# A change to a kernel

A Trainium2 kernel in raw Bass. Each change is traced through the code before it is run; then its result is given, and at the end why.

## The inputs

From the reference program:

~~~python
D_MODEL = 1024
BATCH = 1
SEQ = 256
DEPTH = 2
GRID_W = 64
CTX_LEN = 256
N_MIXERS = 2
EXPAND = 2
D_INNER = EXPAND * D_MODEL
HG_HEAD_DIM = 128
HG_HEADS = D_INNER // HG_HEAD_DIM
HG_CHUNK = 32
N_HG_LAYERS = (DEPTH + 1) // 2
MLA_NOPE_DIM = 128
MLA_ROPE_DIM = 64
MLA_V_DIM = 128
MLA_HEADS = D_INNER // MLA_V_DIM
MLA_Q_RANK = D_MODEL // 4
MLA_KV_RANK = D_MODEL // 8
MLA_SCALE = (MLA_NOPE_DIM + MLA_ROPE_DIM) ** -0.5
N_MLA_LAYERS = DEPTH // 2
ROPE_THETA = 10000.0
ROPE_AXIS_DIM = MLA_ROPE_DIM // 2
Q_BLOCK = 128
NORM_EPS = 1e-6
N_Q_HEADS = 8
N_KV_HEADS = 2
HEAD_DIM = 64
Q_PER_KV = N_Q_HEADS // N_KV_HEADS
ATTN_WIDTH = N_Q_HEADS * HEAD_DIM
KV_WIDTH = N_KV_HEADS * HEAD_DIM
WINDOW = 128
BLOCK = 128
ROPE_BASE = 10000.0
POOL_GROUPS = 4
POOL_GROUP_DIM = 64
POOL_WIDTH = POOL_GROUPS * POOL_GROUP_DIM
POOL_WINDOWS = (2, 4, 8, 16)
FOURIER_GROUPS = 4
FOURIER_GROUP_DIM = 64
FOURIER_WIDTH = FOURIER_GROUPS * FOURIER_GROUP_DIM
N_BRANCHES = 3
D_FF = 2816
def setup_inputs(seed=0):
    out = dict(first_inputs(seed))
    for name, value in second_inputs(seed + 1).items():
        if name != "x":
            out[name + "_2"] = value
    return out
def setup_inputs(seed=0):
    import zlib
    import numpy as np
    out = dict(_drawn_inputs(seed))
    spreads = {}
    factors = {'mla_qa_norm': 2.774,
     'ctx_2': 4.292,
     'norm_mix_2': 8.0,
     'norm_ffn_2': 8.0,
     'attn_sink_2': 8.0,
     'pool_scale_2': 8.0}
    for name, (base, spread) in spreads.items():
        noise = np.random.default_rng([zlib.crc32(name.encode()), seed]).standard_normal(out[name].shape)
        drawn = base * np.exp(spread * noise) if base else spread * noise
        out[name] = __import__('jax').numpy.asarray(drawn.astype(out[name].dtype))
    for name, factor in factors.items():
        out[name] = (out[name] * factor).astype(out[name].dtype)
    return out
~~~

## The kernel

This version passes the check below. Parts that the changes do not touch are left out, as marked.

~~~python
import concourse.bass as bass
from concourse import mybir
from contextlib import ExitStack, contextmanager
import numpy as np
D = 1024
KT = D // 128
CTX = 256
LAT = 256
T = CTX + LAT
NG = T // 128
EPS = 1e-6
HG_HEADS = 16
# ... lines 13 to 21 left out
ATT_SCALE = float(64) ** -0.5
# ... lines 23 to 31 left out
def raised(n):
    return n + 1
# ... lines 34 to 41 left out
    def link(self, ins):
        self.mark(ins)
        self.settle()
    @contextmanager
    def loop(self, first, end, per):
        base = self.n
        with self.eng.Fori(first, end) as i:
            self.n = base + (i - first) * per
            yield i
            if self.max_of(self.n) != base + (end - 1 - first) * per + per:
                raise ValueError(f"a turn links {self.max_of(self.n) - base - (end - 1 - first) * per} steps")
        self.n = base + (end - first) * per
# ... lines 54 to 94 left out
def build(nc, w, const, out):
    F32, I32 = mybir.dt.float32, mybir.dt.int32
    ALU, ACT, AX = mybir.AluOpType, mybir.ActivationFunctionType, mybir.AxisListType.X
    V, S, PE = nc.vector, nc.scalar, nc.tensor
    ctx = ExitStack()
    with ctx:
# ... lines 101 to 104 left out
        ps = ctx.enter_context(nc.psum_tensor("ps", [128, 8, 512], F32))[:, :, :]
        STAT = 7
        def view(ap, *dims, at=0):
            return bass.AP(ap.tensor, ap.offset + at, [list(ap.ap[0])] + [list(d) for d in dims])
# ... lines 109 to 111 left out
        ident = sb("ident", 128)
# ... lines 113 to 124 left out
        sink = sb("sink", 16)
        ARENA = 29100
        arena = sb("arena", ARENA)
# ... lines 128 to 135 left out
        at = Place()
        x_in = at(4 * D).rearrange("p (g d) -> p g d", g=4)
        v_in = [at(128) for _ in range(6)]
        at = Place()
# ... lines 140 to 156 left out
        at = Place()
# ... lines 158 to 167 left out
        vm = [a.rearrange("p (g c) -> p g c", g=NG) for a in (at(NG * 256), sqm[:, 0:NG * 256])]
        Pm = at(4 * T).rearrange("p (b t) -> p b t", b=4)
        PTm = at(2 * NG * LAT).rearrange("p (h g q) -> p h g q", h=2, g=NG)
        stm = at(32).rearrange("p (b n) -> p b n", b=4)
        mla_end = at.at
        at = Place()
        brT = at(8 * T).rearrange("p (k t) -> p k t", k=8)
        yT = at(8 * T).rearrange("p (k t) -> p k t", k=8)
        q_raw = yT[:, 0:4, :]
        kb = at(T)
        k_rot = at(LAT)
# ... lines 179 to 196 stand in the diff
        poolw = at(512).rearrange("p (l a t) -> p l a t", l=2, a=2)
        pooled = at(2 * T).rearrange("p (b t) -> p b t", b=2)
        gts = at(3 * T).rearrange("p (b t) -> p b t", b=3)
        brg = at(3 * T).rearrange("p (b t) -> p b t", b=3)
        ctx2_in = view(pooled, (D, 2), (1, D))
        at = Place()
# ... lines 203 to 225 left out
        mp_full, mp_act_kept, mp_dve_kept, rot_full, z_signed, z_kept = (
            sem("mp_full"), sem("mp_act_kept"), sem("mp_dve_kept"), sem("rot_full"), sem("z_signed"), sem("z_kept"))
        s_full, s_max, s_exp, p_ready, pt_full, pt_kept, pv_full, pv_kept = (
            sem("s_full"), sem("s_max"), sem("s_exp"), sem("p_ready"), sem("pt_full"), sem("pt_kept"), sem("pv_full"),
            sem("pv_kept"))
        in_full, in_act_kept, in_dve_kept, qj_ready, k_turned = (
            sem("in_full"), sem("in_act_kept"), sem("in_dve_kept"), sem("qj_ready"), sem("k_turned"))
        br_full, br_act_kept, br_dve_kept = sem("br_full"), sem("br_act_kept"), sem("br_dve_kept")
# ... lines 234 to 259 left out
        def norm_scalar(act, name, src, sq, n, between=lambda: None):
# ... lines 261 to 317 left out
        def modulate_scalar(act, name, shift, halves):
            act.wait_ge(coef_ready, h_no[name] + 1)
            for k in range(8):
                act.wait_ge(normed, sq_base[name] + k + 1)
                for c in halves:
                    cols = slice(c * 256, c * 256 + 256)
                    S.activation(hT[:, k, cols], hT[:, k, cols], ACT.Identity, scale=coef[:, k, c:c + 1],
                                 bias=shift[:, k, c:c + 1]).then_inc(h_ready, 1)
# ... lines 326 to 440 left out
        def comb(buf, h, u=None):
# ... lines 442 to 507 left out
        LV = (3, 4)
        KTB = (2, 5)
        STB = (3, 4, 2)
        OB = (6, 7)
# ... lines 512 to 582 left out
        def outer_tensor(pe, name, src, n, kts, freed, freed_base, ready, done=()):
            def turn(t, reused):
                for j in range(4):
# ... lines 586 to 590 left out
                    k0 = 0 if reused or j >= len(done) else done[j]
# ... lines 592 to 599 left out
        def wait_strip(eng, name, j, t):
            s = ring.stages[name]
            eng.wait_ge(strips_used, t * s["slots"] + (s["first"] + j + 1))
# ... lines 603 to 663 left out
        def mla_pairs_tensor(pe):
# ... lines 665 to 667 left out
            def pair(p, j, t, more):
# ... lines 669 to 674 left out
                for c in C_ORDER:
                    hd, qg = divmod(c, 2)
                    PE.matmul(ps[:, c, :], qpe[hd * 64:hd * 64 + 64, qg * 128:qg * 128 + 128],
                              kpe[hd * 64:hd * 64 + 64, :], start=False, stop=True).then_inc(s_full, 1)
                if more:
                    mla_project_tensor(pe, p + 1, 1 - j, t + j)
                for n, c in enumerate(C_ORDER):
                    if n == 2 and more:
                        mla_rotate_tensor(pe, p + 1)
                    pe.wait_ge(p_ready, p * 4 + n + 1)
                    if n < 2:
                        pe.wait_ge(s_exp, p * 4 + (2, 4)[n])
                    else:
                        pe.wait_ge(pt_kept, raised(p * 4 + n - 1))
# ... lines 689 to 691 left out
                    mm.then_inc(pt_full, 1)
                if more:
                    pe.wait_ge(mp_act_kept, p * 3 + 4)
                for hd in range(2):
                    pe.wait_ge(pt_kept, raised(p * 4 + hd + 3))
                    for g in range(NG):
                        mm = PE.matmul(ps[:, 4, hd * 256:hd * 256 + 256], vm[j][:, g, hd * 128:hd * 128 + 128],
                                       PTm[:, hd, g, :], start=g == 0, stop=g == NG - 1)
                mm.then_inc(pv_full, 1)
            with pe.Fori(0, PAIRS // 2 - 1) as t:
                for j in range(2):
                    pair(t * 2 + j, j, t, True)
# ... lines 704 to 711 stand in the diff
            n, groups = T - c0, range(2 * l, NG)
            name = f"in{l}"
            ring.wait_loaded(pe, name, 0, 0)
            wj = strip(name, 0, 8)
# ... lines 716 to 718 left out
            mm.then_inc(in_full, 1)
            for g in range(NG):
# ... lines 721 to 725 left out
            for j in range(4):
# ... lines 727 to 729 left out
                for k in range(8):
                    mm = PE.matmul(ps[:, 2 + j, 0:n], wj[:, k, (j % 2) * 128:(j % 2) * 128 + 128], hT[:, k, c0:T],
                                   start=k == 0, stop=k == 7)
                if j % 2:
# ... lines 734 to 744 stand in the diff
                        mm = PE.matmul(ps[:, first_bank + n_g // 2, (n_g % 2) * 256:(n_g % 2) * 256 + 256],
# ... lines 746 to 834 stand in the diff
                        if m == 0:
                            ring.wait_loaded(pe, name, j, t)
                        if j == 0:
                            pe.wait_ge(gates_ready, raised(t * 6 + (3 * m + 24 * l)))
                        wj = strip(name, j, 8)
                        for k in range(8):
                            mm = PE.matmul(ps[:, j, 0:n], wj[:, k, m * 128:m * 128 + 128], hT[:, k, c0:T], start=k == 0, stop=k == 7)
                        if m == 0:
                            mm.then_inc(mg_full, 1)
                        else:
# ... lines 845 to 850 stand in the diff
                        for k in range(k0, k1):
                            mm = PE.matmul(ps[:, 3 + j, 0:n], wj[:, k, m * 128:m * 128 + 128], brT[:, k, c0:T],
                                           start=k == k0, stop=k == k1 - 1)
                        if j < 2 or m == 0:
                            mm.then_inc(mg_full, 1)
                strip_used(mm)
        def wait_merge(eng, l, t, m, bank):
            if m == 1 and bank in (0, 1, 2, 5):
                wait_strip(eng, f"merge{l}", min(bank, 3), t)
            else:
                eng.wait_ge(mg_full, t * 8 + (32 * l + (4 if m else 1) + bank))
        def out_tensor(pe, l):
            n, c0 = T - CTX * l, CTX * l
            pe.wait_ge(gates_ready, raised(24 * l + 24))
            for j in range(4):
                ring.wait_loaded(pe, f"out{l}", j, 0)
                wj = strip(f"out{l}", j, 8)
                for m in range(2):
                    for k in range(8):
                        if j == 0 and m == 0:
                            pe.wait_ge(y_ready, raised(8 * l + k + 1))
# ... lines 872 to 876 left out
        def up_tensor(pe, l):
            n, c0 = T - CTX * l, CTX * l
# ... lines 879 to 897 left out
        def _(pe):
# ... lines 899 to 901 left out
            for n, rows in enumerate(VROWS):
                bank, col = (6, at_) if n < 5 else (7, 0)
# ... lines 904 to 937 left out
            for idx in range(10):
                hg_core_after(pe, PAIRS - 1, idx)
                for j, k in early[4 * idx:4 * idx + 4]:
                    if k == 0:
                        ring.wait_loaded(pe, "hg_out", j, 0)
                    if j == 0 and k == 0:
                        pe.wait_ge(o_ready, raised(EARLY))
                    PE.matmul(ps[:, j, :], strip("hg_out", j, 16)[:, k, :], oz[:, k, :], start=k == 0, stop=False)
            def o_heads(k):
                if k >= EARLY:
                    pe.wait_ge(o_ready, raised(k + 1))
# ... lines 949 to 953 left out
            pe.wait_ge(pv_kept, raised(8))
            pe.wait_ge(ctx2_loaded, 16)
            for k in range(KT):
                for g in range(2):
                    mm = PE.transpose(ps[:, 4 + k // 2, (k % 2) * 256 + g * 128:(k % 2) * 256 + g * 128 + 128],
                                      ctx2_in[:, g, k * 128:k * 128 + 128], ident)
# ... lines 960 to 962 left out
            pe.wait_ge(x_copied, KT + 4)
            norm_tensor(pe, "mla_post", lambda k: ozm[:, k, :], ones, LAT)
            for l in range(2):
# ... lines 966 to 972 stand in the diff
                norm_tensor(pe, f"ffn{l}", lambda k: hT[:, k, 0:n], ones, n)
                up_tensor(pe, l)
                pe.wait_ge(conv_ready, FT * (l + 1))
                outer_tensor(pe, f"down{l}", lambda k: hid[:, k, 0:n], n, FT, x_added, XB[f"down{l}"],
                             lambda k: pe.wait_ge(hid_ready, raised(FT * l + k + 1)))
            norm_tensor(pe, "final", lambda k: hT[:, k, 0:LAT], ones, LAT)
            pe.wait_ge(h_ready, FINAL_READY)
            for k in range(KT):
                for g in range(2):
                    mm = PE.transpose(ps[:, k // 2, (k % 2) * 256 + g * 128:(k % 2) * 256 + g * 128 + 128],
                                      hT[:, k, g * 128:g * 128 + 128], ident)
                if k % 2:
                    mm.then_inc(o_turned, 1)
        def hg_project_scalar(act, i, idx):
            wait_projected(act, i, idx)
            bank = ps[:, idx % 2, :]
            m = idx % 2
            first_turn = isinstance(i, int) and i == 0
            if idx < 4:
# ... lines 992 to 996 left out
                S.activation(k_st[:, d, m * T:m * T + T], bank, ACT.Sigmoid, scale=-1.0).then_inc(act_freed, 1)
# ... lines 998 to 1034 left out
        def mla_scalar(act):
# ... lines 1036 to 1050 left out
            def pair(p, more):
                for n, c in enumerate(C_ORDER):
                    if n == 2 and more:
                        query_keep(p + 1)
                    act.wait_ge(s_max, p * 4 + n + 1)
                    S.activation(Pm[:, c, :], ps[:, c, :], ACT.Exp, scale=MLA_SCALE, bias=stm[:, c, 1:2],
                                 accum_out=stm[:, c, 2:3]).then_inc(s_exp, 1)
                if more:
                    keys_keep(p + 1)
                for n, c in enumerate(C_ORDER):
                    hd, qg = divmod(c, 2)
                    act.wait_ge(pt_full, p * 4 + n + 1)
                    S.activation(PTm[:, hd, :, qg * 128:qg * 128 + 128],
                                 ps[:, 2 + n % 2, :].rearrange("p (g q) -> p g q", g=NG), ACT.Copy).then_inc(pt_kept, 1)
# ... lines 1065 to 1071 left out
        def in_scalar(act, l):
            b = base(l)
            c0 = CTX * l
            act.wait_ge(in_full, b["full"] + 1)
            S.activation(kb, ps[:, 0, :], ACT.Copy).then_inc(in_act_kept, 1)
            for j in range(4):
                if j % 2:
                    wait_strip(act, f"in{l}", 1 + j // 2, 0)
                else:
                    act.wait_ge(in_full, b["full"] + 2 + j // 2)
# ... lines 1082 to 1127 stand in the diff
                for m in range(2):
                    act.wait_ge(mg_read, raised(t * 2 + (m + 8 * l)))
                    for j in range(3):
                        wait_merge(act, l, t, m, j)
                        S.activation(gts[:, j, 0:n], ps[:, j, 0:n], ACT.Sigmoid).then_inc(gates_ready, 1)
        def up_scalar(act, l):
            n = T - CTX * l
            def tap(k, f, part):
                return vecs[:, bass.ds(f + (CONV + (l * 3 + k) * 44 + part * FT), 1)]
            with act.Fori(0, FT // 2) as t:
                for j in range(2):
                    f = t * 2 + j
                    wait_strip(act, f"up{l}", j, t)
                    if j == 0:
                        act.wait_ge(hid_ready, raised(f + FT * l))
                    for part in range(2):
                        S.activation(acc[:, 2 * j + part, 0:n], ps[:, 2 * j + part, 0:n], ACT.Identity,
                                     scale=tap(1, f, part)).then_inc(tap_ready, 1)
                for j in range(2):
                    f = t * 2 + j
                    act.wait_ge(conv_ready, f + (FT * l + 1))
                    S.activation(sgf[:, j, 0:n], acc[:, 2 * j + 1, 0:n], ACT.Sigmoid).then_inc(sf_ready, 1)
        @block.scalar
        def _(act):
# ... lines 1152 to 1194 left out
            for l in range(2):
                n, c0 = T - CTX * l, CTX * l
# ... lines 1197 to 1225 left out
        def hg_scores_vector(dve, st, i, term):
            src = [ps[:, LV[b], :].rearrange("p (u t) -> p u t", u=4) for b in range(2)]
            dst = [A_w[:, 4 * b:4 * b + 4, :] for b in range(2)]
# ... lines 1229 to 1247 left out
        def hg_states_vector(dve, st, i):
            for s in range(3):
                dve.wait_ge(st_full, i * 3 + s + 1)
                for hd in range(2):
                    for d in range(2):
                        src = ps[:, STB[s], (hd * 2 + d) * 128:(hd * 2 + d) * 128 + 128]
                        dst = St[:, d, hd, s, :]
                        if s == 0:
                            ins = V.tensor_copy(dst, src)
                        else:
                            tot = Tw[:, d * PC + (hd * 4 + CHAIN[d][s]) * 128:][:, 0:1]
                            ins = V.scalar_tensor_tensor(dst, St[:, d, hd, s - 1, :], tot, src, ALU.mult, ALU.add)
# ... lines 1260 to 1263 left out
        def hg_gate_vector(dve, i, idx):
# ... lines 1265 to 1267 left out
            bank = ps[:, idx % 2, :]
# ... lines 1269 to 1282 left out
        def post_vector(dve, st, name, gate, gain, c0, n):
# ... lines 1284 to 1287 left out
            for k in range(8):
                dve.wait_ge(normed, sq_base[name] + k + 1)
                for s in range(n // 256):
                    c = s + c0 // 256
                    cols = slice(c0 + s * 256, c0 + s * 256 + 256)
                    ins = V.scalar_tensor_tensor(xT[:, k, cols], hT[:, k, s * 256:s * 256 + 256], coef[:, k, c:c + 1],
                                                 xT[:, k, cols], ALU.mult, ALU.add)
                ins.then_inc(x_added, 1)
        def hg_mods_vector(dve, i, s_):
            name, l, group = mod_tiles(i, s_)
            dst, bias = mod_target(name, l)
            mod_add_vector(dve, mod_number(i, s_), mod_bank(s_), dst, group, bias)
        def rope_vector(st, dst, raw, rot, cos, sin, tmp):
            V.tensor_tensor(tmp, rot, sin, ALU.mult)
            st.link(V.tensor_tensor(dst, raw, cos, ALU.mult))
            return V.tensor_tensor(dst, dst, tmp, ALU.add)
        def mla_vector(dve, st):
# ... lines 1305 to 1331 left out
            def rope_turn(p):
                dve.wait_ge(rot_full, p + 2)
                rope_vector(st, qpe, qpe, ps[:, 5, 256:512], cosm, sinm, qrot).then_inc(mp_dve_kept, 1)
            def pair(p, j, t, more):
                for n, c in enumerate(C_ORDER):
                    dve.wait_ge(s_full, p * 4 + n + 1)
                    st.link(V.reduce_max(stm[:, c, 0:1], ps[:, c, :], AX))
                    V.tensor_scalar(stm[:, c, 1:2], stm[:, c, 0:1], -MLA_SCALE, None, ALU.mult).then_inc(s_max, 1)
                if more:
                    rope_keep(p + 1)
                for n, c in enumerate(C_ORDER):
                    dve.wait_ge(s_exp, p * 4 + n + 1)
                    st.link(V.reciprocal(stm[:, c, 3:4], stm[:, c, 2:3]))
                    V.tensor_scalar(Pm[:, c, :], Pm[:, c, :], stm[:, c, 3:4], None, ALU.mult).then_inc(p_ready, 1)
# ... lines 1346 to 1348 left out
                dve.wait_ge(pv_full, p + 1)
                zs = view(ozm, (1, T), at=p * T)
                V.tensor_tensor(zs, ps[:, 4, :], zs, ALU.mult).then_inc(pv_kept, 1)
# ... lines 1352 to 1354 left out
            with st.loop(0, PAIRS // 2 - 1, 2 * 9) as t:
                for j in range(2):
                    pair(t * 2 + j, j, t, True)
            pair(PAIRS - 2, 0, PAIRS // 2 - 1, True)
            pair(PAIRS - 1, 1, PAIRS // 2 - 1, False)
        def in_vector(dve, st, l):
# ... lines 1361 to 1430 stand in the diff
                for m in range(2):
                    M = t * 2 + m
                    dve.wait_ge(y_ready, raised(M + 8 * l))
                    for j in range(3):
                        dve.wait_ge(gates_ready, raised(M * 3 + (24 * l + j + 1)))
                        wait_merge(dve, l, t, m, 3 + j)
                        ins = V.tensor_tensor(brg[:, j, 0:n], ps[:, 3 + j, 0:n], gts[:, j, 0:n], ALU.mult)
                    ins.then_inc(mg_read, 1)
                    dve.wait_ge(mg_read, raised(M + (8 * l + 1)))
                    st.link(V.tensor_tensor(brg[:, 0, 0:n], brg[:, 0, 0:n], brg[:, 1, 0:n], ALU.add))
                    V.tensor_tensor(view(yT, (1, n), at=M * T + c0), brg[:, 0, 0:n], brg[:, 2, 0:n], ALU.add).then_inc(y_ready, 1)
        def add_gated(k, bank, gate, l):
            for c in range(l, 2):
                cols = view(xT, (1, 256), at=k * T + c * 256)
                ins = V.scalar_tensor_tensor(cols, ps[:, bank, (c - l) * 256:(c - l) * 256 + 256],
                                             gate(k, c), cols, ALU.mult, ALU.add)
            ins.then_inc(x_added, 1)
# ... lines 1448 to 1456 left out
        def up_vector(dve, st, l):
            n, ns = T - CTX * l, 2 - l
            def tap(k, f, part):
                return vecs[:, bass.ds(f + (CONV + (l * 3 + k) * 44 + part * FT), 1)]
            with st.loop(0, FT // 2, 4) as t:
                for j in range(2):
                    f = t * 2 + j
                    dve.wait_ge(tap_ready, f * 2 + (2 * FT * l + 2))
                    for k, (d0, s0) in ((0, (1, 0)), (2, (0, 1))):
                        for part in range(2):
                            a = 2 * j + part
                            dst = view(acc, (256, ns), (1, 255), at=a * T + d0)
                            src = ps[:, a, 0:n].rearrange("p (s t) -> p s t", s=ns)[:, :, s0:s0 + 255]
                            ins = V.scalar_tensor_tensor(dst, src, tap(k, f, part), dst, ALU.mult, ALU.add)
# ... lines 1471 to 1485 left out
        def _(dve):
# ... lines 1487 to 1562 left out
            for l in range(2):
                n, c0 = T - CTX * l, CTX * l
# ... lines 1565 to 1598 left out
        def _(pool):
# ... lines 1600 to 1611 left out
            for l in range(2):
                for g in range(4):
                    e = g % 2 * 64
                    pool.dma_start(poolw[e:e + 64, l, g // 2, e:e + 64], w["pool_w_2"][l, g]).then_inc(tab_loaded, 16)
def tables():
# ... lines 1617 to 1637 left out
    out["rotm"] = turn(32)
    inv = (np.float32(10000.0) ** (-np.arange(16, dtype=f) / np.float32(16))).astype(f)
    ang = np.stack([row[:, None] * inv, col[:, None] * inv], axis=1)
    full = np.repeat(ang[:, :, None, :], 2, axis=2).reshape(LAT, 64)
# ... lines 1642 to 1651 stand in the diff
        for u in range(LAT):
            lo, hi = max(u - win // 2, 0), min(u - win // 2 + win, LAT)
            pm[lo:hi, g, u] = 1.0 / (hi - lo)
            pm[u, g, u] -= 1.0
    out["poolm"] = pm.reshape(2, 128, 4, LAT).transpose(1, 0, 2, 3).astype(f)
    ang = 2 * np.pi * ((np.arange(256)[:, None] * np.arange(256)[None, :]) % 256) / 256
    dt = np.concatenate([np.cos(ang), np.sin(ang)], axis=1) / 16
    out["dftm"] = dt.reshape(2, 128, 512).transpose(1, 0, 2).astype(f)
    ang = 2 * np.pi * ((np.arange(64)[:, None] * np.arange(64)[None, :]) % 64) / 64
    dc = np.zeros((128, 2, 128))
# ... lines 1662 to 1685 left out
~~~

## The check

Each version is built for the chip and then run in the instruction-level simulator with its race detector on. The run must end, and the outputs must be finite and agree with the reference within bounds. A version can fail by a data race, a semaphore race, a deadlock, NaN or inf, wrong values, a read of memory that it has not written, or a refusal by the build. The simulator fills memory that was never written with NaN and refuses most reads of bytes that still belong to an earlier tile.

## Change 1, to the kernel above

~~~diff
--- before.py
+++ after.py
@@ -179,18 +179,17 @@
         vb = at(NG * 128).rearrange("p (g c) -> p g c", g=NG)
         ub = at(NG * 256).rearrange("p (g c) -> p g c", g=NG)
         fb = at(NG * 256).rearrange("p (g c) -> p g c", g=NG)
-        qj = at(T)
-        q_rot = at(LAT)
-        sc = at(4 * T).rearrange("p (b t) -> p b t", b=4)
-        PTb = at(NG * LAT).rearrange("p (g q) -> p g q", g=NG)
-        stb = at(32).rearrange("p (b n) -> p b n", b=4)
+        sc = at(4 * T).rearrange("p (u h t) -> p u h t", u=2, h=2)
+        PTb = at(2 * T).rearrange("p (h t) -> p h t", h=2)
+        stb = at(40).rearrange("p (u n c) -> p u n c", u=2, n=5)
+        nsink = at(16)
         fcs = at(2 * T).rearrange("p (b t) -> p b t", b=2)
         b_tables = at.at
         if mla_end > b_tables:
             raise ValueError("the tables lie over the pairs")
         cosb, sinb, rotb = at(LAT), at(LAT), at(128)
         cosm, sinm, rotm = at(LAT), at(LAT), at(128)
-        amask = at(2 * T).rearrange("p (g t) -> p g t", g=2)
+        amask = at(256).rearrange("p (g t) -> p g t", g=2)
         poolm = at(2 * 4 * 256).rearrange("p (s g t) -> p s g t", s=2, g=4)
         dftm = at(2 * 512).rearrange("p (s t) -> p s t", s=2)
         dftc = at(256).rearrange("p (a t) -> p a t", a=2)
@@ -704,8 +703,38 @@
             pair(PAIRS - 2, 0, PAIRS // 2 - 1, True)
             pair(PAIRS - 1, 1, PAIRS // 2 - 1, False)
         def base(l):
-            return dict(combo=32 + 32 * l, pv=8 + 16 * l, rot=9 + 5 * l, qj=1 + 5 * l, pvk=8 + 4 * l,
+            return dict(unit=32 + 12 * l, ptf=32 + 24 * l, kt=12 * l, pv=8 + 12 * l, rot=9 + 3 * l, qj=1 + 3 * l, pvk=8 + 4 * l,
                         full=5 * l, act=5 * l, dve=3 + 5 * l, br=12 * l, brd=6 * l, bract=4 * l)
+        def att_units(l):
+            return [(j, g) for j in range(4) for g in ((0, 2, 3) if l == 0 else (2, 3))]
+        def att_banks(u):
+            return 2 + 2 * (u % 2)
+        def att_out(j):
+            return 7 if j % 2 == 0 else 0
+        def att_scores_tensor(pe, l, u):
+            b = base(l)
+            j, g = att_units(l)[u]
+            bank = att_banks(u)
+            if u >= 2:
+                pe.wait_ge(s_exp, b["unit"] + u - 1)
+            elif u == 1:
+                pe.wait_ge(qj_ready, b["qj"] + 3)
+            else:
+                pe.wait_ge(qj_ready, b["qj"] + 2)
+            head = lambda h2: slice(h2 * 64, h2 * 64 + 64)
+            if g == 0:
+                for gc in range(2):
+                    for h2 in range(2):
+                        mm = PE.matmul(ps[:, bank + h2, gc * CTX:gc * CTX + CTX], q_raw[head(h2), j, gc * 128:gc * 128 + 128],
+                                       kb[head(h2), 0:CTX], start=True, stop=True)
+            else:
+                q0 = CTX * (1 - l) + (g - 2) * 128
+                for h2 in range(2):
+                    PE.matmul(ps[:, bank + h2, :], q_raw[head(h2), j, q0:q0 + 128], kb[head(h2), :], start=True, stop=False)
+                for h2 in range(2):
+                    mm = PE.matmul(ps[:, bank + h2, (5 - g) * 128:(5 - g) * 128 + 128], ident, amask[:, g - 2, :],
+                                   start=False, stop=True)
+            mm.then_inc(s_full, 1)
         def in_tensor(pe, l):
             b = base(l)
             c0 = CTX * l
@@ -734,11 +763,19 @@
                     strip_used(mm)
                 else:
                     mm.then_inc(in_full, 1)
+            lat = slice(CTX - c0, T - c0)
             for s, first_bank in ((3, 6), (4, 0)):
                 ring.wait_loaded(pe, name, s, 0)
                 if s == 4:
-                    pe.wait_ge(in_act_kept, b["act"] + 1)
+                    pe.wait_ge(in_act_kept, b["act"] + 3)
                     pe.wait_ge(in_dve_kept, b["dve"] + 1)
+                    PE.matmul(ps[:, 2, 0:LAT], rotb, kb[:, CTX:T], start=True, stop=True).then_inc(rot_full, 1)
+                    PE.matmul(ps[:, 3, 0:LAT], rotb, q_raw[:, 0, lat], start=True, stop=True).then_inc(rot_full, 1)
+                    pe.wait_ge(in_act_kept, b["act"] + 5)
+                    for j in range(1, 4):
+                        mm = PE.matmul(ps[:, 4 + j // 3, (j - 1) % 2 * LAT:(j - 1) % 2 * LAT + LAT], rotb, q_raw[:, j, lat],
+                                       start=True, stop=True)
+                    mm.then_inc(rot_full, 1)
                 wj = strip(name, s, 8)
                 for n_g, g in enumerate(groups):
                     for k in range(8):
@@ -746,89 +783,82 @@
                                        hT[:, k, g * 128:g * 128 + 128], wj[:, k, :], start=k == 0, stop=k == 7)
                     if n_g == 1 and l == 0:
                         mm.then_inc(in_full, 1)
+                    if s == 4 and n_g == len(groups) // 2 - 1:
+                        att_scores_tensor(pe, l, 0)
+                        if l == 0:
+                            att_scores_tensor(pe, l, 1)
                 strip_used(mm)
-            pe.wait_ge(in_act_kept, b["act"] + 2)
-            PE.matmul(ps[:, 2, 0:LAT], rotb, kb[:, CTX:T], start=True, stop=True).then_inc(rot_full, 1)
-        def attend_tensor(pe, l):
+            if l == 1:
+                att_scores_tensor(pe, l, 1)
+        def attend_tensor(pe, l, between):
             b = base(l)
-            groups = range(2 * l, NG)
-            nc_, nseq = 2 * len(groups), 2 - l
-            combos = [(h2, g) for h2 in range(2) for g in groups]
-            pe.wait_ge(in_act_kept, b["act"] + 5)
+            units = att_units(l)
+            head = lambda h2: slice(h2 * 64, h2 * 64 + 64)
+            def values(u):
+                j, g = units[u]
+                pe.wait_ge(pt_kept, raised(b["unit"] + u + 1))
+                pe.wait_ge(k_turned, b["kt"] + u + 1)
+                if j >= 2:
+                    pe.wait_ge(pv_kept, raised(b["pvk"] + j - 1))
+                nk, nq, q0 = (2, 256, 0) if g == 0 else (4, 128, g * 128)
+                for kg in range(nk):
+                    for h2 in range(2):
+                        mm = PE.matmul(ps[head(h2), att_out(j), q0:q0 + nq], vb[:, kg, head(h2)], PTb[:, h2, kg * nq:kg * nq + nq],
+                                       start=kg == 0, stop=kg == nk - 1)
+                mm.then_inc(pv_full, 1)
             pe.wait_ge(in_dve_kept, b["dve"] + 5 - 2 * l)
-            pe.wait_ge(qj_ready, b["qj"] + 1)
-            with pe.Fori(0, 4) as j:
-                PE.matmul(ps[:, 0, 0:LAT], rotb, q_raw[:, j, LAT * (1 - l):LAT * (1 - l) + LAT], start=True, stop=True).then_inc(rot_full, 1)
-                pe.wait_ge(qj_ready, j + (b["qj"] + 2))
-                def scores(c):
-                    h2, g = combos[c]
-                    nk = CTX if g < 2 else T
-                    if c >= 4:
-                        pe.wait_ge(s_max, j * nc_ + (b["combo"] + c - 3))
-                    PE.matmul(ps[:, 2 + c % 4, 0:nk], qj[h2 * 64:h2 * 64 + 64, g * 128:g * 128 + 128], kb[h2 * 64:h2 * 64 + 64, 0:nk],
-                              start=True, stop=True).then_inc(s_full, 1)
-                scores(0)
-                scores(1)
-                for s in range(nc_ // 2):
-                    if 2 * s + 2 < nc_:
-                        scores(2 * s + 2)
-                        scores(2 * s + 3)
-                    for c in (2 * s, 2 * s + 1):
-                        h2, g = combos[c]
-                        kgs = 2 if g < 2 else 4
-                        pe.wait_ge(p_ready, j * nc_ + (b["combo"] + c + 1))
-                        pe.wait_ge(pt_kept, raised(j * nc_ + (b["combo"] + c - 1)))
-                        for kg in range(kgs):
-                            mm = PE.transpose(ps[:, (6, 1)[c % 2], kg * 128:kg * 128 + 128],
-                                              sc[:, c % 4, kg * 128:kg * 128 + 128], ident)
-                        mm.then_inc(pt_full, 1)
-                    if s == 0:
-                        pe.wait_ge(pv_kept, raised(j + b["pvk"]))
-                    pe.wait_ge(pt_kept, raised(j * nc_ + (b["combo"] + 2 * s + 2)))
-                    g0 = g - g % 2
-                    for kg in range(kgs):
-                        mm = PE.matmul(ps[h2 * 64:h2 * 64 + 64, 7, g0 * 128:g0 * 128 + 256], vb[:, kg, h2 * 64:h2 * 64 + 64],
-                                       PTb[:, kg, :], start=kg == 0, stop=kg == kgs - 1)
-                    mm.then_inc(pv_full, 1)
+            for u, (j, g) in enumerate(units):
+                if u + 2 < len(units):
+                    att_scores_tensor(pe, l, u + 2)
+                if u:
+                    values(u - 1)
+                pe.wait_ge(p_ready, b["unit"] + u + 1)
+                for h2 in range(2):
+                    if u:
+                        pe.wait_ge(*((pt_kept, raised(b["unit"] + u)) if h2 == 0 else (k_turned, b["kt"] + u)))
+                    for n in range(4):
+                        dst = n if g else n % 2 * 2 + n // 2
+                        mm = PE.transpose(ps[:, (6, 1)[h2], dst * 128:dst * 128 + 128], sc[:, u % 2, h2, n * 128:n * 128 + 128], ident)
+                    mm.then_inc(pt_full, 1)
+            between()
+            values(len(units) - 1)
+        def spectra_tensor(pe, l):
+            n = 0
+            for ct in range(2):
+                for s in range(l, 2):
+                    for st in range(2):
+                        mm = PE.matmul(ps[:, 2 + n, :], fb[:, 2 * s + st, ct * 128:ct * 128 + 128], dftm[:, st, :],
+                                       start=st == 0, stop=st == 1)
+                    mm.then_inc(br_full, 1)
+                    n += 1
         def branches_tensor(pe, l):
             b = base(l)
             seqs = range(l, 2)
-            pe.wait_ge(pv_kept, raised(b["pvk"] + 4))
             for gp in range(2):
                 for s in seqs:
-                    for e in range(2):
-                        for st in range(2):
-                            mm = PE.matmul(ps[e * 64:e * 64 + 64, gp, s * 256:s * 256 + 256],
+                    for st in range(2):
+                        for e in range(2):
+                            mm = PE.matmul(ps[e * 64:e * 64 + 64, (1, 6)[gp], s * 256:s * 256 + 256],
                                            ub[:, 2 * s + st, (2 * gp + e) * 64:(2 * gp + e) * 64 + 64], poolm[:, st, 2 * gp + e, :],
                                            start=st == 0, stop=st == 1)
                 mm.then_inc(br_full, 1)
-            n = 0
-            for ct in range(2):
-                for s in seqs:
-                    bank = 2 + n
-                    for st in range(2):
-                        mm = PE.matmul(ps[:, bank, :], fb[:, 2 * s + st, ct * 128:ct * 128 + 128], dftm[:, st, :],
-                                       start=st == 0, stop=st == 1)
-                    mm.then_inc(br_full, 1)
-                    n += 1
+            def second(ct):
+                for i, s in enumerate(seqs):
+                    n = ct * len(seqs) + i
+                    pe.wait_ge(br_dve_kept, b["brd"] + (n + 1 if n < 2 else n + 3))
+                    dst = ps[:, (7, 4)[ct], s * 256:s * 256 + 256]
+                    PE.matmul(dst, dftc[:, 0, :], fcs[:, n % 2, 0:256], start=True, stop=False)
+                    PE.matmul(dst, dftc[:, 1, :], fcs[:, n % 2, 256:512], start=False, stop=True).then_inc(br_full, 1)
+            second(0)
             for gp in range(2):
-                pe.wait_ge(br_dve_kept, b["brd"] + gp + 1)
-                PE.matmul(ps[:, gp, l * 256:512], poolw[:, l, gp, :], pooled[:, gp, l * 256:512], start=True, stop=True).then_inc(br_full, 1)
-            n = 0
-            for ct in range(2):
-                for s in seqs:
-                    pe.wait_ge(br_dve_kept, b["brd"] + 3 + n)
-                    PE.matmul(ps[:, 6, s * 256:s * 256 + 256] if ct == 0 else ps[:, 7, s * 256:s * 256 + 256], dftc[:, 0, :],
-                              fcs[:, n % 2, 0:256], start=True, stop=False)
-                    mm = PE.matmul(ps[:, 6, s * 256:s * 256 + 256] if ct == 0 else ps[:, 7, s * 256:s * 256 + 256], dftc[:, 1, :],
-                                   fcs[:, n % 2, 256:512], start=False, stop=True)
-                    mm.then_inc(br_full, 1)
-                    n += 1
+                pe.wait_ge(br_dve_kept, b["brd"] + 3 + gp)
+                PE.matmul(ps[:, (3, 6)[gp], l * 256:512], poolw[:, l, gp, :], pooled[:, gp, l * 256:512], start=True, stop=True).then_inc(br_full, 1)
+            second(1)
         def merge_tensor(pe, l):
             b = base(l)
             n, c0 = T - CTX * l, CTX * l
             name = f"merge{l}"
-            pe.wait_ge(br_act_kept, b["bract"] + 4)
+            pe.wait_ge(pv_kept, raised(b["pvk"] + 4))
             with pe.Fori(0, 4) as t:
                 for m in range(2):
                     for j in range(3):
@@ -845,6 +875,7 @@
                             strip_used(mm)
                     if m == 0:
                         ring.wait_loaded(pe, name, 3, t)
+                        pe.wait_ge(br_act_kept, b["bract"] + 4)
                     pe.wait_ge(mg_read, raised(t * 2 + (m + 8 * l)))
                     wj = strip(name, 3, 8)
                     for j, (k0, k1) in enumerate(((0, 4), (4, 6), (6, 8))):
@@ -966,7 +997,7 @@
                 n, c0 = T - CTX * l, CTX * l
                 norm_tensor(pe, f"mix{l}", lambda k: hT[:, k, :], ones, T)
                 in_tensor(pe, l)
-                attend_tensor(pe, l)
+                attend_tensor(pe, l, lambda: spectra_tensor(pe, l))
                 branches_tensor(pe, l)
                 merge_tensor(pe, l)
                 out_tensor(pe, l)
@@ -1082,46 +1113,44 @@
                 S.activation(q_raw[:, j, 0:T - c0], ps[:, 2 + j, 0:T - c0], ACT.Copy).then_inc(in_act_kept, 1)
         def attend_scalar(act, l):
             b = base(l)
-            groups = range(2 * l, NG)
-            nc_ = 2 * len(groups)
-            combos = [(h2, g) for h2 in range(2) for g in groups]
-            with act.Fori(0, 4) as j:
-                def exp(c):
-                    nk = CTX if combos[c][1] < 2 else T
-                    h2 = combos[c][0]
-                    act.wait_ge(s_max, j * nc_ + (b["combo"] + c + 1))
-                    S.activation(sc[:, c % 4, 0:nk], sc[:, c % 4, 0:nk], ACT.Exp, bias=stb[:, c % 4, 1:2],
-                                 accum_out=stb[:, c % 4, 2:3])
-                    S.activation(stb[:, c % 4, 3:4], sink[:, bass.ds(j + (l * 8 + h2 * 4), 1)], ACT.Exp,
-                                 bias=stb[:, c % 4, 1:2]).then_inc(s_exp, 1)
-                def keep(c):
-                    h2, g = combos[c]
-                    kgs = 2 if g < 2 else 4
-                    act.wait_ge(pt_full, j * nc_ + (b["combo"] + c + 1))
-                    if c % 2 == 0:
-                        act.wait_ge(pv_full, j * (nc_ // 2) + (b["pv"] + c // 2))
-                    S.activation(PTb[:, 0:kgs, (g % 2) * 128:(g % 2) * 128 + 128],
-                                 ps[:, (6, 1)[c % 2], 0:kgs * 128].rearrange("p (g q) -> p g q", g=kgs), ACT.Copy).then_inc(pt_kept, 1)
-                exp(0)
-                exp(1)
-                for s in range(nc_ // 2):
-                    if 2 * s + 2 < nc_:
-                        exp(2 * s + 2)
-                        exp(2 * s + 3)
-                    keep(2 * s)
-                    keep(2 * s + 1)
-                act.wait_ge(pv_full, j * (nc_ // 2) + (b["pv"] + nc_ // 2))
-                S.activation(view(brT, (1, T - CTX * l), at=j * T + CTX * l), ps[:, 7, CTX * l:T], ACT.Copy).then_inc(pv_kept, 1)
+            units = att_units(l)
+            def exps(u):
+                j, g = units[u]
+                act.wait_ge(s_max, b["unit"] + u + 1)
+                if u >= 2:
+                    act.wait_ge(pt_full, b["ptf"] + 2 * u - 2)
+                n, nk = (4, 256) if g == 0 else (2, 512)
+                for c in range(n):
+                    h2, k0 = c * nk // T, c * nk % T
+                    S.activation(sc[:, u % 2, h2, k0:k0 + nk], ps[:, att_banks(u) + h2, k0:k0 + nk], ACT.Exp, scale=ATT_SCALE,
+                                 bias=stb[:, u % 2, 1, c:c + 1], accum_out=stb[:, u % 2, 3, c:c + 1])
+                S.activation(stb[:, u % 2, 2, 0:n], stb[:, u % 2, 2, 0:n], ACT.Exp).then_inc(s_exp, 1)
+            def heads_out(j):
+                act.wait_ge(pv_full, b["pv"] + (j + 1) * (3 - l))
+                S.activation(brT[:, j, CTX * l:T], ps[:, att_out(j), CTX * l:T], ACT.Copy).then_inc(pv_kept, 1)
+            exps(0)
+            for u, (j, g) in enumerate(units):
+                if u + 1 < len(units):
+                    exps(u + 1)
+                act.wait_ge(pt_full, b["ptf"] + 2 * u + 1)
+                if u:
+                    act.wait_ge(pv_full, b["pv"] + u)
+                S.activation(PTb[:, 0, :], ps[:, 6, :], ACT.Copy).then_inc(pt_kept, 1)
+                if u and units[u - 1][0] < j:
+                    heads_out(j - 1)
+            heads_out(3)
         def branches_scalar(act, l):
             b = base(l)
             ns = 2 - l
+            def four(ct):
+                act.wait_ge(br_full, b["br"] + (3 * ns + 2 if ct == 0 else 4 * ns + 4))
+                S.activation(brT[:, 6 + ct, l * 256:T], ps[:, (7, 4)[ct], l * 256:T], ACT.Copy).then_inc(br_act_kept, 1)
+            four(0)
             for gp in range(2):
-                act.wait_ge(br_full, b["br"] + 2 + 2 * ns + gp + 1)
-                S.activation(brT[:, 4 + gp, l * 256:T], ps[:, gp, l * 256:T], ACT.Identity,
+                act.wait_ge(br_full, b["br"] + 3 * ns + 2 + gp + 1)
+                S.activation(brT[:, 4 + gp, l * 256:T], ps[:, (3, 6)[gp], l * 256:T], ACT.Identity,
                              scale=vecs[:, PSC + 2 * l + gp:PSC + 2 * l + gp + 1]).then_inc(br_act_kept, 1)
-            for ct in range(2):
-                act.wait_ge(br_full, b["br"] + 4 + 2 * ns + ns * (ct + 1))
-                S.activation(brT[:, 6 + ct, l * 256:T], ps[:, 6 + ct, l * 256:T], ACT.Copy).then_inc(br_act_kept, 1)
+            four(1)
         def merge_scalar(act, l):
             n = T - CTX * l
             with act.Fori(0, 4) as t:
@@ -1361,70 +1390,79 @@
             b = base(l)
             wait_strip(dve, f"in{l}", 0, 0)
             V.tensor_copy(vb.rearrange("p g c -> p (g c)"), ps[:, 1, :]).then_inc(in_dve_kept, 1)
-            for s, buf, bank in ((3, ub, 6), (4, fb, 0)):
-                for n in range(2 - l):
-                    if n == 0 and l == 0:
-                        dve.wait_ge(in_full, b["full"] + 1 + s)
-                    else:
-                        wait_strip(dve, f"in{l}", s, 0)
-                    g = 2 * l + 2 * n
-                    V.tensor_copy(buf[:, g:g + 2, :], ps[:, bank + n, :]).then_inc(in_dve_kept, 1)
+            def keep(s, buf, bank, n):
+                if n == 0 and l == 0:
+                    dve.wait_ge(in_full, b["full"] + 1 + s)
+                else:
+                    wait_strip(dve, f"in{l}", s, 0)
+                g = 2 * l + 2 * n
+                V.tensor_copy(buf[:, g:g + 2, :], ps[:, bank + n, :]).then_inc(in_dve_kept, 1)
+            if l == 0:
+                V.tensor_scalar(nsink, sink, -1.0, None, ALU.mult)
+            for n in range(2 - l):
+                keep(3, ub, 6, n)
             dve.wait_ge(rot_full, b["rot"] + 1)
             rope_vector(st, kb[:, CTX:T], kb[:, CTX:T], ps[:, 2, 0:LAT], cosb, sinb, k_rot).then_inc(qj_ready, 1)
+            lat = slice(CTX * (1 - l), CTX * (1 - l) + LAT)
+            dve.wait_ge(rot_full, b["rot"] + 2)
+            rope_vector(st, q_raw[:, 0, lat], q_raw[:, 0, lat], ps[:, 3, 0:LAT], cosb, sinb, fcs[:, 0, 0:LAT]).then_inc(qj_ready, 1)
+            dve.wait_ge(rot_full, b["rot"] + 3)
+            three = lambda ap: view(ap, (0, 3), (1, LAT))
+            rope_vector(st, q_raw[:, 1:4, lat], q_raw[:, 1:4, lat], view(ps[:, 4, :], (LAT, 3), (1, LAT)), three(cosb), three(sinb),
+                        view(sc, (LAT, 3), (1, LAT))).then_inc(qj_ready, 1)
+            if l == 0:
+                att_top_vector(dve, st, l, 0)
+                keep(4, fb, 0, 0)
+                att_top_vector(dve, st, l, 1)
+                keep(4, fb, 0, 1)
+            else:
+                att_top_vector(dve, st, l, 0)
+                keep(4, fb, 0, 0)
+                att_top_vector(dve, st, l, 1)
+        def att_top_vector(dve, st, l, u):
+            b = base(l)
+            j, g = att_units(l)[u]
+            nh = 2 if g == 0 else 1
+            n, nk = 2 * nh, T // nh
+            heads = lambda ap: view(ap, (4, 2), (0, nh), at=l * 8 + j)
+            part = lambda k: view(stb, (nh, 2), (1, nh), at=(u % 2) * 20 + k * 4)
+            dve.wait_ge(s_full, b["unit"] + u + 1)
+            st.link(V.reduce_max(stb[:, u % 2, 0, 0:n], view(ps[:, att_banks(u), :], (nk, n), (1, nk)), AX))
+            st.link(V.scalar_tensor_tensor(part(1), part(0), -ATT_SCALE, heads(nsink), ALU.mult, ALU.min))
+            V.tensor_tensor(part(2), part(1), heads(sink), ALU.add).then_inc(s_max, 1)
         def attend_vector(dve, st, l):
             b = base(l)
-            groups = range(2 * l, NG)
-            nc_ = 2 * len(groups)
-            combos = [(h2, g) for h2 in range(2) for g in groups]
-            lat0 = CTX * (1 - l)
-            with st.loop(0, 4, 1 + 4 * nc_) as j:
-                dve.wait_ge(rot_full, j + (b["rot"] + 2))
-                raw = view(q_raw, (1, LAT), at=j * T + lat0)
-                V.tensor_tensor(q_rot, ps[:, 0, 0:LAT], sinb, ALU.mult)
-                if l == 0:
-                    V.tensor_copy(qj[:, 0:CTX], view(q_raw, (1, CTX), at=j * T))
-                st.link(V.tensor_tensor(qj[:, CTX:T], raw, cosb, ALU.mult))
-                V.tensor_tensor(qj[:, CTX:T], qj[:, CTX:T], q_rot, ALU.add).then_inc(qj_ready, 1)
-                def top(c):
-                    h2, g = combos[c]
-                    nk = CTX if g < 2 else T
-                    x = sc[:, c % 4, 0:nk]
-                    dve.wait_ge(s_full, j * nc_ + (b["combo"] + c + 1))
-                    if c >= 4:
-                        dve.wait_ge(pt_full, j * nc_ + (b["combo"] + c - 3))
-                    if g < 2:
-                        st.link(V.tensor_scalar(x, ps[:, 2 + c % 4, 0:nk], ATT_SCALE, None, ALU.mult))
-                    else:
-                        st.link(V.scalar_tensor_tensor(x, ps[:, 2 + c % 4, 0:nk], ATT_SCALE, amask[:, g - 2, :], ALU.mult, ALU.add))
-                    st.link(V.reduce_max(stb[:, c % 4, 0:1], x, AX))
-                    V.tensor_scalar(stb[:, c % 4, 1:2], stb[:, c % 4, 0:1], sink[:, bass.ds(j + (l * 8 + h2 * 4), 1)], -1.0,
-                                    ALU.max, ALU.mult).then_inc(s_max, 1)
-                def norm(c):
-                    h2, g = combos[c]
-                    nk = CTX if g < 2 else T
-                    dve.wait_ge(s_exp, j * nc_ + (b["combo"] + c + 1))
-                    st.link(V.tensor_tensor(stb[:, c % 4, 4:5], stb[:, c % 4, 2:3], stb[:, c % 4, 3:4], ALU.add))
-                    st.link(V.reciprocal(stb[:, c % 4, 5:6], stb[:, c % 4, 4:5]))
-                    V.tensor_scalar(sc[:, c % 4, 0:nk], sc[:, c % 4, 0:nk], stb[:, c % 4, 5:6], None, ALU.mult).then_inc(p_ready, 1)
-                top(0)
-                top(1)
-                for s in range(nc_ // 2):
-                    if 2 * s + 2 < nc_:
-                        top(2 * s + 2)
-                        top(2 * s + 3)
-                    norm(2 * s)
-                    norm(2 * s + 1)
+            units = att_units(l)
+            for u, (j, g) in enumerate(units):
+                n, nk = (4, 256) if g == 0 else (2, 512)
+                dve.wait_ge(s_exp, b["unit"] + u + 1)
+                st.link(V.tensor_tensor(stb[:, u % 2, 3, 0:n], stb[:, u % 2, 3, 0:n], stb[:, u % 2, 2, 0:n], ALU.add))
+                st.link(V.reciprocal(stb[:, u % 2, 4, 0:n], stb[:, u % 2, 3, 0:n]))
+                for c in range(n):
+                    x = view(sc, (1, nk), at=(u % 2) * 2 * T + c * nk)
+                    ins = V.tensor_scalar(x, x, stb[:, u % 2, 4, c:c + 1], None, ALU.mult)
+                ins.then_inc(p_ready, 1)
+                if u + 2 < len(units):
+                    att_top_vector(dve, st, l, u + 2)
+                dve.wait_ge(pt_full, b["ptf"] + 2 * u + 2)
+                if u:
+                    dve.wait_ge(pv_full, b["pv"] + u)
+                V.tensor_copy(PTb[:, 1, :], ps[:, 1, :]).then_inc(k_turned, 1)
         def branches_vector(dve, l):
             b = base(l)
             ns = 2 - l
+            def spectra(n):
+                dve.wait_ge(br_full, b["br"] + n + 1)
+                if n >= 2:
+                    dve.wait_ge(br_full, b["br"] + 2 * ns + 2 + n - 1)
+                V.tensor_copy(fcs[:, n % 2, :], ps[:, 2 + n, :]).then_inc(br_dve_kept, 1)
+            for n in range(2):
+                spectra(n)
             for gp in range(2):
-                dve.wait_ge(br_full, b["br"] + gp + 1)
-                V.tensor_copy(pooled[:, gp, l * 256:T], ps[:, gp, l * 256:T]).then_inc(br_dve_kept, 1)
-            for n in range(2 * ns):
-                dve.wait_ge(br_full, b["br"] + 3 + n)
-                if n >= 2:
-                    dve.wait_ge(br_full, b["br"] + 4 + 2 * ns + n - 1)
-                V.tensor_copy(fcs[:, n % 2, :], ps[:, 2 + n, :]).then_inc(br_dve_kept, 1)
+                dve.wait_ge(br_full, b["br"] + 2 * ns + gp + 1)
+                V.tensor_copy(pooled[:, gp, l * 256:T], ps[:, (1, 6)[gp], l * 256:T]).then_inc(br_dve_kept, 1)
+            for n in range(2, 2 * ns):
+                spectra(n)
         def merge_vector(dve, st, l):
             n, c0 = T - CTX * l, CTX * l
             with st.loop(0, 4, 2) as t:
@@ -1642,10 +1680,10 @@
     out["cosb"] = np.tile(np.cos(full).T, (2, 1)).astype(f)
     out["sinb"] = np.tile(np.sin(full).T, (2, 1)).astype(f)
     out["rotb"] = turn(16)
-    am = np.zeros((128, 2, T), f)
+    am = np.zeros((128, 2, 128), f)
     q = np.arange(LAT).reshape(2, 128)
     for g in range(2):
-        am[:, g, CTX:] = np.where(np.abs(q[g][:, None] - np.arange(LAT)[None, :]) <= 128, 0, -1e30)
+        am[:, g] = np.where(np.abs(q[g][:, None] - q[1 - g][None, :]) <= 128, 0, -8e30)
     out["amask"] = am
     pm = np.zeros((LAT, 4, LAT), np.float64)
     for g, win in enumerate((2, 4, 8, 16)):
~~~

### Trace

1. The diff, hunk by hunk.
   - Arena: `qj`, `q_rot` go. `sc`, `PTb`, `stb` get new shapes. `nsink` (16) is new. `amask` shrinks to 256.
   - `base` is recounted; `att_units`, `att_banks`, `att_out`, `att_scores_tensor` are new.
   - `in_tensor`: all rotations move between strips 3 and 4 (banks 2 to 5), and scores 0 and 1 go in around strip 4.
   - `attend_tensor`: unrolled units; transposes to banks 6 and 1, values to 7 and 0. `spectra_tensor` uses banks 2 up.
   - `branches_tensor`: banks 1, 6, then 7, 3, 6, 4. `merge_tensor`: its first wait is `pv_kept`, and `br_act_kept` moves inside.
   - ACT: `exps`, `heads_out`, new branch order. DVE: `keep`, three ropes, `att_top_vector`, new attend and branch loops.
   - `amask` becomes [128,2,128] with -8e30.

2. Space. The replaced run was 512+256+2048+1024+32 = 3872 words and is now 2048+1024+40+16 = 3128. `b_tables` therefore falls by 744, and the arena total falls further with `amask`. The guard `if mla_end > b_tables` becomes tighter. With the printed sizes `b_tables` is 8192+512+256+512+1024+1024+3128+1024 = 15672. The sizes behind `mla_end` are partly left out, so that guard stays open.

3. Does `nsink`, written only `if l == 0`, survive to layer 1? It sits at words 14632 to 14648. If the feed-forward buffers start at a fresh `Place()`, the visible ones would be `hid` 22*512 = 11264, `acc` 2048 and `sgf` 1024, together 14336. Their layout is left out; the sizes fit below 14632 but do not prove it.

4. Rotations. `in_act_kept` +3 covers `kb`, `q_raw` 0 and 1, freeing banks 2 and 3. The +5 frees 4 and 5. j=1,2,3 land at bank 4 column 0, bank 4 column 256, bank 5 column 0, which is exactly `view(ps[:, 4, :], (LAT, 3), (1, LAT))`. `rot_full` and `qj_ready` each rise three times a layer, matching 9+3l and 1+3l. Each in-place rope follows the `rot_full` of its reader. Its temporaries, `k_rot`, `fcs` and `sc`, are idle then; `exps(0)` waits for an `s_max` that DVE raises after the ropes and a `st.link`. Closed.

5. Does strip 4 deadlock with the scores? Layer 0 PE: rotations, groups 0 and 1 (`in_full`), scores 0 (needs `qj` +2), scores 1 (+3), groups 2 and 3, `strip_used`. DVE: ropes, top 0, keep bank 0, top 1, keep bank 1. Each DVE wait names earlier PE work. Layer 1: scores 0 after group 2, scores 1 after `strip_used`; DVE does top 0, keep, top 1. No cycle.

6. Scores. Unit (0,0) puts queries gc at columns gc*256 of bank 2+h2; each start follows a finished group. For g=2 the mask goes to columns 384:512, for g=3 to 256:384, the opposite latent group, agreeing with `q[1 - g]`. Same-group distances stay below 128 and context keys are unmasked. The `ident` matmul adds onto columns whose written bits its predecessor set. -8e30 times 1/8 is -1e30: finite, and exp gives 0. q0 is 256 or 384 for l=0 and 0 or 128 for l=1, right for `q_raw`.

7. Softmax indices. For g=0, `reduce_max` yields four columns h2*2+gc; `exps` uses c*256//512 and c*256%512, the same order. `heads` reads l*8+h2*4+j with step 0 over gc, as the old index did. min(-scale*max, -sink) is the negated maximum; adding sink gives the sink's exponent. Scaling before exp is consistent. `nsink` is issued before linked DVE ropes whose completion precedes its read. The load wait for `sink` ahead of this earlier read is in omitted lines.

8. Unit counters. Layer 0 has 12 units, layer 1 has 8. At u=0: PE issues scores 2 after `s_exp` 33, then transposes after `p_ready` 33; `pt_full` reaches 34. ACT runs exps 1, waits 33, copies half 0. DVE runs top 2, waits 34, copies half 1. At u=5: PE scores 7 waits `s_exp` 38, values 4 waits `pt_kept` raised(37) and `k_turned` 5; ACT exps 6 waits `pt_full` 42, meaning units 0 to 4, and `sc` slot 0 was last unit 4. At u=11: no new scores; values 10, transposes, spectra, then values 11 at `k_turned` 12. Every wait names a strictly earlier stage, so no cycle. Layer 1 starts at 44, 56, 12 and 20, matching `base`. `k_turned` starting from 0 needs no earlier increment; none is printed, though MLA lines are omitted.

9. Values. For g=0, n=gc*2+kg goes to kg*2+gc, so `PTb` block kg holds 256 queries. For g of 2 and 3 the block is kg. Are interleaved h2 groups in one bank safe? They write partitions 0:64 and 64:128. The Trainium skill's PSUM page gives the zero region as bank times the quadrants written, so neither clears the other. The same holds for the pool matmuls with e innermost.

10. Output banks. j=2 waits for `heads_out(0)` through `pv_kept` raised(9), done at ACT's u=3; j=3 waits raised(10), done at u=6. No cycle. `heads_out` for j waits `pv_full` 8+(j+1)*3, all units of j.

11. Spectra write banks 2 to 5 after `p_ready` of the last unit, hence after its exp: free. Pools write 1 and 6 after `values(last)` waited for both copies. Is bank 7 free for `second(0)`? `heads_out(2)` precedes the PTb copies of units 10 and 11 on ACT, a strict FIFO by the Trainium skill's tensor engine page, and PE waited for those copies. It closes there.

12. Branch counts, l=0: `br_full` 1-4 spectra, 5-6 pools, 7-8 second(0), 9-10 poolw, 11-12 second(1). DVE keeps spectra 0,1, pooled 0,1, spectra 2,3: values 1 to 6, so n=2 waits 5 and n=3 waits 6. `fcs` reuse waits 7 and 8. Bank 3 for poolw was emptied at 2; bank 6 at 4; bank 4 at 5. ACT waits 8, 9, 10, 12. For l=1: spectra 1-2, pools 3-4, second(0) 5, poolw 6-7, second(1) 8; ACT's constants are 5, 6, 7, 8. They agree.

13. Merge. Gates write banks 0, 1, 2, emptied by `pv_kept` +4, `br_dve_kept` 3 and 1. Banks 3 to 5 and the `brT` reads follow `pe.wait_ge(br_act_kept, b["bract"] + 4)` at m=0; bank 5 was emptied at `br_dve_kept` 6, waited for in `second(1)`. ACT finishes its branches before its merge sigmoids, so the later wait is reachable.

14. Weighing. No printed line yields a race, cycle or wrong index. The riskiest new access is `second(0)` into bank 7, closed by the `pt_kept` waits in `values`. What remains open is unseen layout: `mla_end`, the life of `nsink`, the `k_turned` history and the load waits. The forecast is a pass.

Verdict before the run: it passes the check (chance of passing: 77 in 100).

### Result

The version passed the check.

## Why change 1 passed

A near version failed with a data race:

~~~text
RaceCondition: Single-core race (core 0)
WRITE(arena) without proper synchronization with prior op READ(arena) which is PE instruction #3326, but this WRITE is only synchronized with PE instructions through #3323.
Prior Instruction I-3036 :  PE Matmult out=[dt.float32@ps_set+640:[[4096, 128], [1, 128]]] in=[dt.float32@ident_set:[[128, 128], [1, 128]], dt.float32@arena_set+12288:[[29100, 128], [1, 128]]] start_tensor_calc=True stop_tensor_calc=True is_transpose=True tile_size=(128, 128) tile_position=(0, 0) 
[cut]
~~~

From that version to this one:

~~~diff
--- before.py
+++ after.py
@@ -1118,4 +1118,6 @@
                 j, g = units[u]
                 act.wait_ge(s_max, b["unit"] + u + 1)
+                if u >= 2:
+                    act.wait_ge(pt_full, b["ptf"] + 2 * u - 2)
                 n, nk = (4, 256) if g == 0 else (2, 512)
                 for c in range(n):
~~~

The easiest break is `sc`, which has two slots. `exps(u)` overwrites the slot that PE transposes for unit u-2. `s_max` cannot order this: in `attend_vector` the top of unit u is issued right after unit u-2's `p_ready`, before that turn's `pt_full` wait, and its scores precede those transposes on PE. The earlier ACT wait, `b["ptf"] + 2 * u + 1`, covers only the first head's four transposes of its unit. The line that holds is `act.wait_ge(pt_full, b["ptf"] + 2 * u - 2)`: two increments for each unit through u-2.

The near version lacks exactly this wait, and its message fits. `sc` begins at arena word 11520, so 12288 is slot 0, second head, n=2. For g=0 that goes to dst 1, bank 1, ps word 640, as printed. PE #3323 is then the last transpose of the first head, where `pt_full` stood, and #3326 is the third of the second. The message does not name the writer; likely it is `exps` two units later. The rule, an overwrite must be ordered after every earlier read, comes from the message.

The trace in hindsight. The forecast was right. Step 8 decided it: at u=5 it has "ACT exps 6 waits `pt_full` 42, meaning units 0 to 4", and 32 + 2*6 - 2 = 42, ten increments for five units. It did not say that no other wait covers the second head, which the near run shows. Steps 2, 3, 7 and 8 left doubts resting on omitted lines: `mla_end`, the life of `nsink`, the load of `sink` and the history of `k_turned`. The pass settles all four, the `mla_end` guard in the build and the other three for the simulator only; a chip run is not run.

To carry over. When scores, softmax and transposes are pipelined over two slots across engines, check that each overwrite of a slot that the transposes read waits for the last transpose of the unit that used it, not for the first of two increments or a signal raised earlier in that unit.
